# A change to a kernel

A Trainium2 kernel in Tile. Each change is traced through the code before it is run; then its result is given, and at the end why.

## The inputs

From the reference program:

~~~python
D_MODEL = 1024
BATCH = 1
SEQ = 1024
DEPTH = 2
HEAD_DIM = 64
ROT_DIM = HEAD_DIM // 4
ROPE_THETA = 500000.0
A_HEADS = (D_MODEL // 2) // (2 * HEAD_DIM)
B_HEADS = (D_MODEL // 2) // HEAD_DIM
KV_LORA = D_MODEL // 4
IDX_HEADS = 4
IDX_DIM = 64
TOPK_MAX = 256
QBLOCK = 128
C_WIDTH = D_MODEL // 2
CONV_W = 3
POOL_WINDOWS = (2, 4, 8, 16)
POOL_WIDTH = D_MODEL // 2
POOL_GROUP = POOL_WIDTH // len(POOL_WINDOWS)
MEM_LEN = 256
X_HEADS = 4
X_HEAD_DIM = D_MODEL // 8
D_FF = 4 * D_MODEL
EPS = 1e-6
N_EVEN = (DEPTH + 1) // 2
N_ODD = DEPTH // 2
EVEN_SPLITS = (A_HEADS * 2 * HEAD_DIM, A_HEADS * 2 * HEAD_DIM, A_HEADS * 2 * HEAD_DIM,
               B_HEADS * HEAD_DIM, KV_LORA, IDX_HEADS * IDX_DIM, IDX_DIM, IDX_HEADS)
EVEN_IN = sum(EVEN_SPLITS)
ODD_SPLITS = (C_WIDTH, C_WIDTH, C_WIDTH, POOL_WIDTH)
ODD_IN = sum(ODD_SPLITS)
kernel_name = 'hybrid_diff_dsa_conv_pool_trunk'
~~~

## The kernel

This version passes the check below. Parts that the changes do not touch are left out, as marked.

~~~python
from contextlib import ExitStack
import numpy as np
import concourse.bass as bass
import concourse.tile as tile
from concourse import mybir
from concourse.masks import make_identity
F32 = mybir.dt.float32
F32R = mybir.dt.float32r
BF = mybir.dt.bfloat16
I32 = mybir.dt.int32
AF = mybir.ActivationFunctionType
ALU = mybir.AluOpType
AX = mybir.AxisListType
PSUM = bass.MemoryType.PSUM
DRAM = bass.MemoryType.DRAM
P = 128
D = 1024
S = 1024
NC = D // P
NT = S // P
HW_ = 512
EPS = 1e-6
TOPK = 256
NEG = -1e30
BIG = 3.0e38
LAM_INIT = 0.8 - 0.6 * float(np.exp(-0.3 * 0))
INV = [float(v) for v in (np.float32(500000.0) ** (-np.arange(0, 16, 2, dtype=np.float32) / np.float32(16.0))).astype(np.float32)]
# ... lines 28 to 34 stand in the diff
         w_pool, pool_scale, w_out_o, out, dbg=None):
    nc = tc.nc
    act = nc.scalar.activation
    V = nc.vector
    G = nc.gpsimd
    dbg = dbg or {}
    def tap(name, ap):
        if name in dbg:
            nc.sync.dma_start(dbg[name], ap)
    top = ExitStack()
    def pool(name, space=None, st=top, bufs=1):
        kw = {} if space is None else dict(space=space)
        return st.enter_context(tc.tile_pool(name=name, bufs=bufs, **kw))
    cp = pool("const")
    dr = pool("dram", DRAM)
# ... lines 50 to 55 stand in the diff
    G.memset(ones_d, 1.0 / D)
    ones_h = cp.tile([P, P], F32, name="ones_h")
    G.memset(ones_h, 1.0 / P)
    epst = cp.tile([P, 1], F32, name="epst")
    G.memset(epst, EPS)
    grow = cp.tile([P, P], F32, name="grow")
    G.memset(grow, 0.0)
    gat = {}
    row = 0
    for nm, ap in (("g_mix", g_mix), ("g_xattn", g_xattn), ("g_mem", g_mem), ("g_mlp", g_mlp),
                   ("conv_w", conv_w.rearrange("o i c -> (o i) c")), ("pool_scale", pool_scale),
                   ("gq_x", gq_x), ("gk_x", gk_x), ("g_kv_b", g_kv_b), ("g_sub_a", g_sub_a)):
        v = ap.rearrange("l (c p) -> (l c) p", p=P)
        n = v.shape[0]
        nc.scalar.dma_start(grow[row:row + n, :], v)
        gat[nm] = row
        row += n
    gcol = cp.tile([P, P], F32, name="gcol")
# ... lines 74 to 83 stand in the diff
    def zero(o, like):
        V.tensor_scalar(o, like, BIG, 0.0, op0=ALU.is_gt, op1=ALU.mult)
    def mm3(ps, a, b, first, last):
        (aH, aL), (bH, bL) = a, b
        nc.tensor.matmul(ps, aH, bH, start=first, stop=False)
        nc.tensor.matmul(ps, aH, bL, start=False, stop=False)
        nc.tensor.matmul(ps, aL, bH, start=False, stop=last)
    def newton(o, v, y, t, eps):
        V.scalar_tensor_tensor(t, v, eps, y, op0=ALU.add, op1=ALU.mult)
        V.scalar_tensor_tensor(t, t, -0.5, y, op0=ALU.mult, op1=ALU.mult)
        V.scalar_tensor_tensor(o, t, 1.5, y, op0=ALU.add, op1=ALU.mult)
    def rsqrt(o, ms, y, t, scale=1.0):
        if scale != 1.0:
            V.tensor_scalar(ms, ms, scale, None, op0=ALU.mult)
        act(y, ms, AF.Ln, bias=epst)
# ... lines 99 to 116 stand in the diff
    def kcols(w, c0, n):
        return w.rearrange("(c p) n -> p c n", p=P)[:, :, c0:c0 + n]
    att = ExitStack()
    ap_ = pool("att", st=att)
    bias = ap_.tile([P, EOFF[NT]], BF, name="bias")
    fq = ap_.tile([P, NT, 16], F32, name="fq")
    nfq = ap_.tile([P, NT, 16], F32, name="nfq")
    fk = ap_.tile([P, NT, 16], F32, name="fk")
    lam = ap_.tile([P, 1], F32, name="lam")
    tri = ap_.tile([P, 256], BF, name="tri")
    identb = ap_.tile([P, P], BF, name="identb")
    V.tensor_copy(identb, ident)
    G.memset(tri, 0.0)
    G.affine_select(tri[:, :P], tri[:, :P], pattern=[[-1, P]], compare_op=ALU.is_ge, fill=NEG, base=0,
                    channel_multiplier=1)
    G.memset(tri[:, P:], NEG)
    V.tensor_copy(bias[:, 0:256], tri)
    G.memset(bias[:, 256:384], 0.0)
    V.tensor_copy(bias[:, 384:512], tri[:, :P])
    p1 = ExitStack()
    lp = pool("p1", st=p1)
    opp = pool("op1", st=p1)
    psp = pool("ps1", PSUM, st=p1)
    wunit = mk_w(p1, 4)
    def mm(name):
        return psp.tile([P, 512], F32, name=name, tag="mm", bufs=8)
    def op(name):
        return opp.tile([P, HW_], F32R, name=name, tag="op", bufs=32)
    def tmp(name, dt=F32):
        return lp.tile([P, 512], dt, name=name, tag="tmp", bufs=4)
    def sm(name, shape):
        return lp.tile(shape, F32, name=name, tag=name)
    xs = []
    for t in range(NT):
# ... lines 151 to 159 stand in the diff
    ssq = sm("ssq", [P, NT])
    r = sm("r", [P, NT])
    r16 = sm("r16", [P, NT])
# ... lines 163 to 175 stand in the diff
                nc.tensor.transpose(ps[:, i * P:(i + 1) * P], xs[4 * hf + i][:, c * P:(c + 1) * P], ident)
            H, L = op("xgH"), op("xgL")
# ... lines 178 to 213 stand in the diff
        return t_
    gqa = grow_bc(gq_a, 64, "gqa")
    gka = grow_bc(gk_a, 64, "gka")
    gqb = grow_bc(gq_b, 64, "gqb")
    gkb = grow_bc(gk_b, 64, "gkb")
    gki = grow_bc(g_kidx, 64, "gki")
    l1 = grow_bc(lam_q1, 64, "l1", tag="qky", bufs=4)
    l2 = grow_bc(lam_k1, 64, "l2", tag="qky", bufs=4)
    l3 = grow_bc(lam_q2, 64, "l3", tag="qky", bufs=4)
    l4 = grow_bc(lam_k2, 64, "l4", tag="qky", bufs=4)
    le = sm("le", [P, 2])
    V.tensor_mul(l1, l1, l2)
    V.tensor_mul(l3, l3, l4)
    V.tensor_reduce(le[:, 0:1], l1, axis=AX.X, op=ALU.add)
    V.tensor_reduce(le[:, 1:2], l3, axis=AX.X, op=ALU.add)
    act(le, le, AF.Exp)
    V.tensor_sub(lam, le[:, 0:1], le[:, 1:2])
    V.tensor_scalar(lam, lam, LAM_INIT, None, op0=ALU.add)
    def rope(E, v, t0, nt, nh, tag):
        co = cosT[:, t0:t0 + nt, None, :].to_broadcast([P, nt, nh, 8])
        si = sinT[:, t0:t0 + nt, None, :].to_broadcast([P, nt, nh, 8])
        a, b = v[:, :, :, 0:8], v[:, :, :, 8:16]
        sh = [P, nt, nh, 8]
        n = nt * nh * 8
        if n > 64:
            ts_ = [tmp("rp")[:, :n] for i in range(4)]
        else:
            ts_ = [lp.tile([P, n], F32, name=f"rp{i}", tag=f"rp{i}", bufs=2) for i in range(4)]
        ts_ = [z.rearrange("p (a b c) -> p a b c", a=nt, b=nh) for z in ts_]
        E.tensor_mul(ts_[0], a, co)
        E.tensor_mul(ts_[1], b, si)
        E.tensor_mul(ts_[2], b, co)
        E.tensor_mul(ts_[3], a, si)
# ... lines 247 to 474 stand in the diff
                for i in range(2):
                    nc.tensor.transpose(ps[:, (2 * d_ + i) * P:(2 * d_ + i + 1) * P],
                                        mnat[i][:, (c + d_) * P:(c + d_ + 1) * P], ident)
            H, L = op("mH"), op("mL")
            for d_ in range(2):
# ... lines 480 to 487 stand in the diff
            kk = tmp("mkk")[:, :256]
# ... lines 489 to 503 stand in the diff
                    H, L = mo[c]
                    sl = slice(i * P, (i + 1) * P)
                    mm3(ps, (H[:, sl], L[:, sl]), (w[c // 4][0][:, c % 4, :], w[c // 4][1][:, c % 4, :]),
                        c == 0, c == NC - 1)
# ... lines 508 to 513 stand in the diff
    p2 = ExitStack()
    up = pool("p2", st=p2)
    psp2 = pool("ps2", PSUM, st=p2)
    def pm2(name):
        return psp2.tile([P, 512], F32, name=name, tag="mm", bufs=4)
    mix = []
    for u in range(8):
        isA = u < 4
# ... lines 522 to 534 stand in the diff
        G.tensor_sub(qs[:, :, :, 64:128], qv, qs[:, :, :, 0:64].bitcast(F32))
        V.tensor_copy(qs[:, :, :, 128:192], qs[:, :, :, 0:64].bitcast(F32))
        kv_ = kt.rearrange("p t (h e) -> p t h e", h=2)
        G.tensor_mul(kv_, kv_, fk[:, :, 2 * u:2 * u + 2][:, :, :, None].to_broadcast([P, NT, 2, 64]))
        ks = up.tile([P, NT, 2, 128], F32R, name="ks", tag="stk", bufs=1)
        act(ks[:, :, :, 0:64], kv_, AF.Copy)
        G.tensor_sub(ks[:, :, :, 64:128], kv_, ks[:, :, :, 0:64].bitcast(F32))
        qT = up.tile([P, NT, 4, P], F32R, name="qT", tag="qT", bufs=2)
        kT = up.tile([P, 2, S], F32R, name="kT", tag="kT", bufs=2)
        for g in range(4):
            ps = pm2("ktp")
            for c in range(2):
                for i in range(2):
                    nc.tensor.transpose(ps[:, (2 * c + i) * P:(2 * c + i + 1) * P],
                                        ks[:, 2 * g + i, c, :].bitcast(F32), ident)
            V.tensor_copy(kT[:, :, 256 * g:256 * g + 256], ps.rearrange("p (c n) -> p c n", c=2))
        for t in range(NT):
            ps = pm2("qtp")
            for c in range(2):
                for j in range(2):
                    nc.tensor.transpose(ps[:, (2 * c + j) * P:(2 * c + j + 1) * P],
                                        qs[:, t, c, 64 * j:64 * j + 128].bitcast(F32), ident)
            act(qT[:, t].rearrange("p a b -> p (a b)"), ps, AF.Copy)
        if isA:
            vH = up.tile([P, NT, P], F32R, name="vH", tag="vH", bufs=2)
            vL = up.tile([P, NT, P], F32R, name="vL", tag="vL", bufs=2)
            act(vH, vt, AF.Copy)
            G.tensor_sub(vL, vt, vH.bitcast(F32))
        else:
            vH = up.tile([P, NT, 4, 64], F32R, name="vHb", tag="vH", bufs=2)
            vL = up.tile([P, NT, 4, 64], F32R, name="vLb", tag="vL", bufs=2)
            vv = vt.rearrange("p t (h e) -> p t h e", h=2)
# ... lines 567 to 571 left out
        for j in range(4):
            nh = 1 if isA else 2
            PT = []
            for h in range(nh):
                pair = []
                for nm in ("PH", "PL"):
                    t_ = up.tile([P, NT, 256], F32R, name=nm, tag="PT", bufs=4)
# ... lines 579 to 581 left out
            for t in (2 * j, 2 * j + 1):
                ext = EXT[t]
# ... lines 584 to 588 left out
                for c in range(2):
                    ps = psp2.tile([P, 1024], F32, name="lg", tag="lg", bufs=2)
                    for k0 in range(0, ext, 512):
                        kn = min(512, ext - k0)
# ... lines 593 to 604 left out
                    if isA:
                        V.tensor_reduce(mx[:, c:c + 1], ps[:, :ext], axis=AX.X, op=ALU.max)
                        src = ps
                    else:
                        V.tensor_tensor_reduce(pt[:, :ext], ps[:, :ext], bias[:, EOFF[t]:EOFF[t] + ext],
                                               op0=ALU.add, op1=ALU.max, scale=1.0, scalar=-3e38,
                                               accum_out=mx[:, c:c + 1])
                        src = pt
                    hd = 2 * u + c
                    V.tensor_mul(nb[:, c:c + 1], mx[:, c:c + 1], nfq[:, t, hd:hd + 1])
                    act(pt[:, :ext], src[:, :ext], AF.Exp, bias=nb[:, c:c + 1], scale=fq[:, t, hd:hd + 1],
                        accum_out=su[:, c:c + 1])
# ... lines 617 to 631 left out
                for h, pp in enumerate(heads):
                    for k0 in range(0, t + 1, 4):
                        kn = min(4, t + 1 - k0)
# ... lines 635 to 651 left out
            dst = mx_[:, j * 256:(j + 1) * 256]
            if isA:
                sq = up.tile([P, 256], F32, name="asq", tag="asq", bufs=1)
# ... lines 655 to 659 left out
                t2 = up.tile([P, 256], F32, name="at", tag="at", bufs=1)
# ... lines 661 to 672 left out
    wunit = mk_w(top, 4)
    def mm(name):
        return psp3.tile([P, 512], F32, name=name, tag="mm", bufs=8)
    def op(name):
        return opp3.tile([P, HW_], F32R, name=name, tag="op", bufs=32)
    def tmp(name, dt=F32):
        return lp3.tile([P, 512], dt, name=name, tag="tmp", bufs=5)
    hs = [slice(0, HW_), slice(HW_, S)]
    xT = []
    for c in range(NC):
        t_ = xp.tile([P, S], F32, name=f"xT{c}")
        nc.sync.dma_start(t_, xTd[c])
        xT.append(t_)
    class Stage:
# ... lines 687 to 691 left out
        def chunk(self, hf, c):
            src = xT[c][:, hs[hf]]
# ... lines 694 to 721 left out
        for hf in range(2):
# ... lines 723 to 731 left out
    for hf in range(2):
# ... lines 733 to 740 left out
    def cross(l, s, nxt):
        ph = ExitStack()
# ... lines 743 to 753 left out
        scale = float(P) ** -0.5
        wq = [wunit(kcols(wq_x[l], h * P, P), NC, P, "wq") for h in range(4)]
        o = [[None] * 4 for _ in range(2)]
        for hf in range(2):
# ... lines 758 to 774 left out
            PT = [[(op("PH"), op("PL")) for _ in range(2)] for _ in range(4)] if False else None
            PT = [[None, None] for _ in range(4)]
# ... lines 777 to 860 left out
    G.iota(rec, pattern=[[1, 16]], base=1, channel_multiplier=0, allow_small_or_imprecise_dtypes=True)
# ... lines 862 to 867 left out
        for hf in range(2):
# ... lines 869 to 922 left out
        for hf in range(2):
# ... lines 924 to 949 left out
        ps = mm("fin")
# ... lines 951 to 962 left out
def kernel(**inputs):
# ... lines 964 to 967 left out
    for name in _INS:
        a = np.ascontiguousarray(inputs[name])
        arrays[f"in_{name}_dram"] = a
        args.append(nc.dram_tensor(f"in_{name}_dram", a.shape, mybir.dt.from_np(a.dtype), kind="ExternalInput").ap())
    args.append(nc.dram_tensor("out_0_dram", (1, S, D), F32, kind="ExternalOutput").ap())
# ... lines 973 to 976 left out
~~~

## The check

Each version is built for the chip and then run in the instruction-level simulator with its race detector on. The run must end, and the outputs must be finite and agree with the reference within bounds. A version can fail by a data race, a semaphore race, a deadlock, NaN or inf, wrong values, a read of memory that it has not written, or a refusal by the build. The simulator fills memory that was never written with NaN and refuses most reads of bytes that still belong to an earlier tile. Tile gives a tile its slot at its first write; tiles of one tag take their slots in the order in which the code first writes them, while other ready work may be reordered; a deadlock over slots is found when the kernel is built.

## Change 1, to the kernel above

~~~diff
--- before.py
+++ after.py
@@ -28,7 +28,17 @@
 EXT = [max(256, (t + 1) * P) for t in range(NT)]
 EOFF = [sum(EXT[:t]) for t in range(NT + 1)]
 SOFF = [sum(EXT[2:t]) for t in range(2, NT + 1)]
-HALF_PI = float(np.pi / 2)
+def drain(gen):
+    for _ in gen:
+        pass
+def weave(side, filler, each=None):
+    for want in side:
+        want = want if each is None else each
+        while want > 0:
+            v = next(filler, None)
+            if v is None:
+                break
+            want -= v
 def body(tc, x, mem, positions, g_mix, g_xattn, g_mem, g_mlp, wq_x, wkv_x, gq_x, gk_x,
          wo_x, w_up, w_down, w_in_e, gq_a, gk_a, lam_q1, lam_k1, lam_q2, lam_k2,
          g_sub_a, g_kv_b, w_kv_up_b, gq_b, gk_b, g_kidx, w_out_e, w_in_o, conv_w,
@@ -50,6 +60,7 @@
     auxp = pool("aux")
     def aux(name, dt=F32):
         return auxp.tile([P, 1040], dt, name=name, tag="aux", bufs=8)
+    nc.scalar.preload_act_table_set("natural_log_exp_and_others")
     ident = cp.tile([P, P], F32, name="ident")
     make_identity(nc, ident)
     ones_d = cp.tile([P, P], F32, name="ones_d")
@@ -74,10 +85,10 @@
     def gc(nm, i):
         j = gat[nm] + i
         return gcol[:, j:j + 1]
-    def split(src, H, L, scale=None):
+    def split(src, H, L, scale=None, E=None):
         if scale is None:
             act(H, src, AF.Copy)
-            V.tensor_sub(L, src, H.bitcast(F32))
+            (E or V).tensor_sub(L, src, H.bitcast(F32))
         else:
             act(H, src, AF.Copy, scale=scale)
             V.scalar_tensor_tensor(L, src, scale, H.bitcast(F32), op0=ALU.mult, op1=ALU.subtract)
@@ -99,18 +110,16 @@
         act(y, y, AF.Exp, scale=-0.5)
         newton(o, ms, y, t, EPS)
     xTd = dr.tile([NC, P, S], F32, name="xTd")
-    qd = dr.tile([S, D], F32, name="qd")
-    kd = dr.tile([S, D], F32, name="kd")
-    vd = dr.tile([S, D], F32, name="vd")
+    qkvd = dr.tile([S, 8, 3, P], F32, name="qkvd")
     mkvd = dr.tile([2, 2, P, 1024], F32, name="mkvd")
     def mk_w(st, n):
         wp = pool("wp", st=st)
-        def wunit(src, a, b, name):
+        def wunit(src, a, b, name, E=None):
             raw = wp.tile([P, 1024], F32, name=name + "r", tag="wr", bufs=2)
             nc.sync.dma_start(raw[:, :a * b].rearrange("p (a b) -> p a b", a=a), src)
             H = wp.tile([P, 1024], F32R, name=name + "h", tag="wh", bufs=n)
             L = wp.tile([P, 1024], F32R, name=name + "l", tag="wl", bufs=n)
-            split(raw[:, :a * b], H[:, :a * b], L[:, :a * b])
+            split(raw[:, :a * b], H[:, :a * b], L[:, :a * b], E=E)
             return (H[:, :a * b].rearrange("p (a b) -> p a b", a=a),
                     L[:, :a * b].rearrange("p (a b) -> p a b", a=a))
         return wunit
@@ -151,9 +160,9 @@
         xt = aux(f"x{t}")
         nc.sync.dma_start(xt[:, :D], x[0, t * P:(t + 1) * P, :])
         xs.append(xt)
-    widx = []
-    for i, (k0, k1) in enumerate(((0, 3), (3, 6), (6, 8))):
-        widx.append(wunit(kcols(w_in_e[0], 2304, 324)[:, k0:k1, :], k1 - k0, 324, f"wi{i}"))
+        if t == 3:
+            widx = [wunit(kcols(w_in_e[0], 2304, 324)[:, k0:k1, :], k1 - k0, 324, "wi", V)
+                    for k0, k1 in ((0, 3), (3, 6), (6, 8))]
     pg = mm("pg")
     nc.tensor.transpose(pg[:, :P], grow, ident)
     V.tensor_copy(gcol, pg[:, :P])
@@ -163,13 +172,7 @@
     ry = sm("ry", [P, NT])
     rt = sm("rt", [P, NT])
     xg = [[None] * NC for _ in range(2)]
-    for hf in range(2):
-        for t in range(4 * hf, 4 * hf + 4):
-            jk = lp.tile([P, 1024], BF, name="junk", tag="junk", bufs=1)
-            act(jk, xs[t][:, :D], AF.Square, accum_out=ssq[:, t:t + 1])
-        sl = slice(4 * hf, 4 * hf + 4)
-        rsqrt(r[:, sl], ssq[:, sl], ry[:, sl], rt[:, sl], 1.0 / D)
-        V.tensor_scalar(r16[:, sl], r[:, sl], 1.0 / 16.0, None, op0=ALU.mult)
+    def prep_x(hf):
         for c in range(NC):
             ps = mm("xtp")
             for i in range(4):
@@ -178,36 +181,59 @@
             split(ps, H, L, gc("g_mix", c))
             xg[hf][c] = (H, L)
             xc = tmp("xc")
-            V.tensor_copy(xc, ps)
-            nc.scalar.dma_start(xTd[c, :, hf * HW_:(hf + 1) * HW_], xc)
+            if c % 2:
+                V.tensor_copy(xc, ps)
+            else:
+                act(xc, ps, AF.Copy)
+            nc.sync.dma_start(xTd[c, :, hf * HW_:(hf + 1) * HW_], xc)
+            yield 0.5
+    def stat_x(hf):
+        for t in range(4 * hf, 4 * hf + 4):
+            jk = lp.tile([P, 1024], BF, name="junk", tag="junk", bufs=1)
+            act(jk, xs[t][:, :D], AF.Square, accum_out=ssq[:, t:t + 1])
+        sl = slice(4 * hf, 4 * hf + 4)
+        rsqrt(r[:, sl], ssq[:, sl], ry[:, sl], rt[:, sl], 1.0 / D)
+        V.tensor_scalar(r16[:, sl], r[:, sl], 1.0 / 16.0, None, op0=ALU.mult)
+    drain(prep_x(0))
+    stat_x(0)
     cosT = lp.tile([P, NT, 8], F32, name="cosT")
     sinT = lp.tile([P, NT, 8], F32, name="sinT")
     posi = lp.tile([P, NT], I32, name="posi")
     nc.scalar.dma_start(posi, positions.rearrange("o (t p) -> p (o t)", p=P))
     posf = sm("posf", [P, NT])
     V.tensor_copy(posf, posi)
-    ang = sm("ang", [P, NT, 8])
+    ang = lp.tile([P, NT, 8], F32, name="ang", tag="qky", bufs=4)
     for i in range(8):
         V.tensor_scalar(ang[:, :, i], posf, INV[i], None, op0=ALU.mult)
-    nn = sm("nn", [P, NT, 8])
-    rr = sm("rr", [P, NT, 8])
+    nn = lp.tile([P, NT, 8], F32, name="nn", tag="qky", bufs=4)
+    rr = lp.tile([P, NT, 8], F32, name="rr", tag="qky", bufs=4)
     c1, c2 = 6.25, 17.0 / 512.0
     rest = 2 * np.pi - c1 - c2
     c3 = float(np.round(rest * 2 ** 22) / 2 ** 22)
     c4 = float(np.float32(rest - c3))
     MAGIC = 12582912.0
-    for tb, off, ph in ((sinT, 0.0, 0.0), (cosT, 0.25, HALF_PI)):
-        V.tensor_scalar(nn, ang, float(1 / (2 * np.pi)), off, op0=ALU.mult, op1=ALU.add)
-        V.tensor_scalar(nn, nn, MAGIC, None, op0=ALU.add)
-        V.tensor_scalar(nn, nn, MAGIC, None, op0=ALU.subtract)
-        V.scalar_tensor_tensor(rr, nn, -c1, ang, op0=ALU.mult, op1=ALU.add)
-        V.scalar_tensor_tensor(rr, nn, -c2, rr, op0=ALU.mult, op1=ALU.add)
-        V.scalar_tensor_tensor(rr, nn, -c3, rr, op0=ALU.mult, op1=ALU.add)
-        V.scalar_tensor_tensor(rr, nn, -c4, rr, op0=ALU.mult, op1=ALU.add)
-        if ph:
-            V.tensor_scalar(rr, rr, ph, None, op0=ALU.add)
-        V.tensor_scalar(rr, rr, 3.1415925, -3.1415925, op0=ALU.min, op1=ALU.max)
-        act(tb, rr, AF.Sin)
+    V.tensor_scalar(nn, ang, float(1 / (2 * np.pi)), None, op0=ALU.mult)
+    V.tensor_scalar(nn, nn, MAGIC, None, op0=ALU.add)
+    V.tensor_scalar(nn, nn, MAGIC, None, op0=ALU.subtract)
+    for cc, src in ((c1, ang), (c2, rr), (c3, rr), (c4, rr)):
+        V.scalar_tensor_tensor(rr, nn, -cc, src, op0=ALU.mult, op1=ALU.add)
+    V.tensor_scalar(rr, rr, 0.5, None, op0=ALU.mult)
+    r2 = lp.tile([P, NT, 8], F32, name="r2", tag="qky", bufs=4)
+    V.tensor_mul(r2, rr, rr)
+    def horner(o, cs):
+        V.tensor_scalar(o, r2, cs[-1], cs[-2], op0=ALU.mult, op1=ALU.add)
+        for cc in cs[-3::-1]:
+            V.tensor_mul(o, o, r2)
+            V.tensor_scalar(o, o, cc, None, op0=ALU.add)
+    fac = [1.0]
+    for i in range(1, 16):
+        fac.append(fac[-1] * i)
+    horner(nn, [(-1.0) ** i / fac[2 * i + 1] for i in range(7)])
+    V.tensor_mul(nn, nn, rr)
+    horner(rr, [(-1.0) ** i / fac[2 * i] for i in range(8)])
+    V.scalar_tensor_tensor(sinT, nn, 2.0, rr, op0=ALU.mult, op1=ALU.mult)
+    V.scalar_tensor_tensor(cosT, nn, -2.0, nn, op0=ALU.mult, op1=ALU.mult)
+    V.tensor_scalar(cosT, cosT, 1.0, None, op0=ALU.add)
     def grow_bc(ap, n, nm, **kw):
         t_ = lp.tile([P, n], F32, name=nm, **kw)
         nc.scalar.dma_start(t_, ap.to_broadcast([P, n]))
@@ -247,228 +273,310 @@
         E.tensor_sub(a, ts_[0], ts_[1])
         E.tensor_add(b, ts_[2], ts_[3])
     idxs = lp.tile([P, NT, 324], F32, name="idxs")
-    for t in range(NT):
-        ps = mm("pidx")
-        hf, i = divmod(t, 4)
-        for c in range(NC):
-            H, L = xg[hf][c]
-            wH, wL = widx[c // 3]
+    def idx_proj(ts_):
+        for t in ts_:
+            ps = mm("pidx")
+            hf, i = divmod(t, 4)
             sl = slice(i * P, (i + 1) * P)
-            mm3(ps[:, :324], (H[:, sl], L[:, sl]), (wH[:, c % 3, :], wL[:, c % 3, :]), c == 0, c == NC - 1)
-        act(idxs[:, t, :320], ps[:, :320], AF.Copy, scale=r[:, t:t + 1])
-        act(idxs[:, t, 320:324], ps[:, 320:324], AF.Copy, scale=r16[:, t:t + 1])
-    kiv = idxs[:, :, 256:320]
-    ksq = tmp("ksq").rearrange("p (a b) -> p a b", a=NT)
-    act(ksq, kiv, AF.Square)
-    kms = sm("kms", [P, NT])
+            for c in range(NC):
+                H, L = xg[hf][c]
+                wH, wL = widx[c // 3]
+                mm3(ps[:, :324], (H[:, sl], L[:, sl]), (wH[:, c % 3, :], wL[:, c % 3, :]), c == 0, c == NC - 1)
+            act(idxs[:, t, :320], ps[:, :320], AF.Copy, scale=r[:, t:t + 1])
+            act(idxs[:, t, 320:324], ps[:, 320:324], AF.Copy, scale=r16[:, t:t + 1])
+            yield 3.3
+    px = prep_x(1)
+    next(px)
+    weave(px, idx_proj(range(4)), 1.65)
+    stat_x(1)
+    ki_ms = sm("kms", [P, NT])
     kf = sm("kf", [P, NT])
-    V.tensor_reduce(kms, ksq, axis=AX.X, op=ALU.add)
-    rsqrt(kf, kms, ry, rt, 1.0 / 64)
-    V.tensor_mul(kiv, kiv, kf[:, :, None].to_broadcast([P, NT, 64]))
-    V.tensor_mul(kiv, kiv, gki[:, None, :].to_broadcast([P, NT, 64]))
-    rope(V, idxs[:, :, :320].rearrange("p t (h e) -> p t h e", e=64), 0, NT, 5, "i")
-    tap("idxs", idxs)
     kis = aux("kis", F32R)[:, :1024].rearrange("p (t e) -> p t e", t=NT)
-    act(kis[:, :, :64], kiv, AF.Copy)
-    V.tensor_sub(kis[:, :, 64:], kiv, kis[:, :, :64].bitcast(F32))
     kiT = aux("kiT", F32R)
-    for g in range(2):
+    def idx_fin(hf):
+        sl = slice(4 * hf, 4 * hf + 4)
+        kiv = idxs[:, sl, 256:320]
+        ksq = tmp("ksq")[:, :256].rearrange("p (a b) -> p a b", a=4)
+        act(ksq, kiv, AF.Square)
+        V.tensor_reduce(ki_ms[:, sl], ksq, axis=AX.X, op=ALU.add)
+        rsqrt(kf[:, sl], ki_ms[:, sl], ry[:, sl], rt[:, sl], 1.0 / 64)
+        V.tensor_mul(kiv, kiv, kf[:, sl, None].to_broadcast([P, 4, 64]))
+        V.tensor_mul(kiv, kiv, gki[:, None, :].to_broadcast([P, 4, 64]))
+        rope(V, idxs[:, sl, :320].rearrange("p t (h e) -> p t h e", e=64), 4 * hf, 4, 5, "i")
+        act(kis[:, sl, :64], kiv, AF.Copy)
+        V.tensor_sub(kis[:, sl, 64:], kiv, kis[:, sl, :64].bitcast(F32))
+    def kit(hf):
         ps = mm("kitp")
         for i in range(4):
-            nc.tensor.transpose(ps[:, i * P:(i + 1) * P], kis[:, 4 * g + i, :].bitcast(F32), ident)
-        V.tensor_copy(kiT[:, g * 512:(g + 1) * 512], ps)
+            nc.tensor.transpose(ps[:, i * P:(i + 1) * P], kis[:, 4 * hf + i, :].bitcast(F32), ident)
+        V.tensor_copy(kiT[:, hf * 512:(hf + 1) * 512], ps)
+    ip = idx_proj(range(4, 8))
+    next(ip)
+    idx_fin(0)
+    next(ip)
+    next(ip)
+    kit(0)
+    next(ip)
+    idx_fin(1)
+    tap("idxs", idxs)
     isc = lp.tile([P, SOFF[-1]], F32, name="isc")
     def iview(t):
         return isc[:, SOFF[t - 2]:SOFF[t - 2] + EXT[t]]
-    for t in range(2, NT):
-        qs = lp.tile([P, 4, 192], F32R, name="qis", tag="qis", bufs=2)
-        qv = idxs[:, t, :256].rearrange("p (h e) -> p h e", h=4)
-        act(qs[:, :, 0:64], qv, AF.Copy)
-        V.tensor_sub(qs[:, :, 64:128], qv, qs[:, :, 0:64].bitcast(F32))
-        act(qs[:, :, 128:192], qv, AF.Copy)
-        qT = aux("qiT", F32R)
-        for j in range(2):
-            ps = mm("qitp")
-            for h in range(4):
-                nc.tensor.transpose(ps[:, h * P:(h + 1) * P], qs[:, h, 64 * j:64 * j + 128].bitcast(F32), ident)
-            V.tensor_copy(qT[:, j * 512:(j + 1) * 512], ps)
-        ext = EXT[t]
-        for k0 in range(0, ext, 512):
-            kn = min(512, ext - k0)
-            m0 = min(k0, ext - 256) if kn < 256 else k0
-            mn = max(kn, 256)
-            dst = iview(t)[:, k0:k0 + kn]
-            for h in range(4):
-                ps = mm("isc")
-                for j in range(2):
-                    nc.tensor.matmul(ps[:, :mn], qT[:, j * 512 + h * P:j * 512 + (h + 1) * P], kiT[:, m0:m0 + mn],
-                                     start=j == 0, stop=j == 1)
-                rl = tmp("rl")
-                act(rl[:, :kn], ps[:, k0 - m0:k0 - m0 + kn], AF.Relu)
-                wi = idxs[:, t, 320 + h:321 + h]
-                if h == 0:
-                    V.tensor_scalar(dst, rl[:, :kn], wi, None, op0=ALU.mult)
-                else:
-                    V.scalar_tensor_tensor(dst, rl[:, :kn], wi, dst, op0=ALU.mult, op1=ALU.add)
-        dg = iview(t)[:, t * P:(t + 1) * P]
-        G.affine_select(dg, dg, pattern=[[-1, P]], compare_op=ALU.is_ge, fill=-BIG, base=0, channel_multiplier=1)
-    tap("isc", isc)
     NS = NT - 2
-    junk = lp.tile([P, 1024], BF, name="junk", tag="junk", bufs=1)
     cnt = sm("cnt", [P, NS])
     krow = sm("krow", [P, NS])
     sgn = sm("sgn", [P, NS])
     kext = sm("kext", [P, NS])
-    for i in range(NS):
-        G.memset(kext[:, i:i + 1], float(EXT[i + 2] - TOPK + 1 - TOPK))
-        V.tensor_scalar(junk[:, :EXT[i + 2]], iview(i + 2), 0.0, None, op0=ALU.is_ge, op1=ALU.add,
-                        accum_out=cnt[:, i:i + 1])
-    V.tensor_scalar(sgn, cnt, float(TOPK), None, op0=ALU.is_lt)
-    V.tensor_mul(krow, sgn, kext)
-    V.tensor_scalar(krow, krow, float(TOPK), None, op0=ALU.add)
-    V.tensor_scalar(sgn, sgn, -2.0, 1.0, op0=ALU.mult, op1=ALU.add)
-    for i in range(NS):
-        V.tensor_scalar(iview(i + 2), iview(i + 2), sgn[:, i:i + 1], None, op0=ALU.mult)
     bits = lp.tile([P, NS], I32, name="bits")
     cand = lp.tile([P, NS], I32, name="cand")
     keep = lp.tile([P, NS], I32, name="keep")
+    need = sm("need", [P, NS])
+    xthr = sm("xthr", [P, NS])
     G.memset(bits, 0)
-    for b in range(30, -1, -1):
-        V.tensor_scalar(cand, bits, 1 << b, None, op0=ALU.bitwise_or)
+    for i in range(NS):
+        G.memset(kext[:, i:i + 1], float(EXT[i + 2] - TOPK + 1 - TOPK))
+    def jnk():
+        return lp.tile([P, 1024], BF, name="junk", tag="junk", bufs=1)
+    DV = [i for i in range(NS) if i % 2]
+    AC = [i for i in range(NS) if i % 2 == 0]
+    COL = {i: k for k, i in enumerate(DV + AC)}
+    ND = len(DV)
+    jact = lp.tile([P, 896], BF, name="jact")
+    kact = sm("kact", [P, NS])
+    def topk():
+        qTs = {}
+        def q_prep(t):
+            qs = lp.tile([P, 4, 192], F32R, name="qis", tag="qis", bufs=2)
+            qv = idxs[:, t, :256].rearrange("p (h e) -> p h e", h=4)
+            act(qs[:, :, 0:64], qv, AF.Copy)
+            V.tensor_sub(qs[:, :, 64:128], qv, qs[:, :, 0:64].bitcast(F32))
+            act(qs[:, :, 128:192], qv, AF.Copy)
+            qTs[t] = (qs, aux("qiT", F32R))
+        def q_tr(t):
+            qs, qT = qTs[t]
+            for j in range(2):
+                ps = mm("qitp")
+                for h in range(4):
+                    nc.tensor.transpose(ps[:, h * P:(h + 1) * P], qs[:, h, 64 * j:64 * j + 128].bitcast(F32), ident)
+                if j:
+                    V.tensor_copy(qT[:, j * 512:(j + 1) * 512], ps)
+                else:
+                    act(qT[:, j * 512:(j + 1) * 512], ps, AF.Copy)
+        q_prep(2)
+        q_prep(3)
+        yield 1.
+        kit(1)
+        q_tr(2)
+        yield 1.
+        for t in range(2, NT):
+            i = t - 2
+            qs, qT = qTs[t]
+            ext = EXT[t]
+            for k0 in range(0, ext, 512):
+                kn = min(512, ext - k0)
+                m0 = min(k0, ext - 256) if kn < 256 else k0
+                mn = max(kn, 256)
+                dst = iview(t)[:, k0:k0 + kn]
+                for h in range(4):
+                    ps = mm("isc")
+                    for j in range(2):
+                        nc.tensor.matmul(ps[:, :mn], qT[:, j * 512 + h * P:j * 512 + (h + 1) * P],
+                                         kiT[:, m0:m0 + mn], start=j == 0, stop=j == 1)
+                    rl = tmp("rl")
+                    act(rl[:, :kn], ps[:, k0 - m0:k0 - m0 + kn], AF.Relu)
+                    wi = idxs[:, t, 320 + h:321 + h]
+                    if h == 0:
+                        V.tensor_scalar(dst, rl[:, :kn], wi, None, op0=ALU.mult)
+                    else:
+                        V.scalar_tensor_tensor(dst, rl[:, :kn], wi, dst, op0=ALU.mult, op1=ALU.add)
+                    if h == 1 and k0 == 0:
+                        if t + 1 < NT:
+                            q_tr(t + 1)
+                        if t + 2 < NT:
+                            q_prep(t + 2)
+                    yield 0.6
+            dg = iview(t)[:, t * P:(t + 1) * P]
+            G.affine_select(dg, dg, pattern=[[-1, P]], compare_op=ALU.is_ge, fill=-BIG, base=0,
+                            channel_multiplier=1)
+        tap("isc", isc)
+        yield 1.
         for i in range(NS):
-            V.tensor_scalar(junk[:, :EXT[i + 2]], iview(i + 2), cand[:, i:i + 1].bitcast(F32), None,
-                            op0=ALU.is_ge, op1=ALU.add, accum_out=cnt[:, i:i + 1])
-        V.tensor_tensor(keep, cnt, krow, op=ALU.is_ge)
-        V.copy_predicated(bits, keep, cand)
-    thr = bits.bitcast(F32)
-    V.tensor_scalar(krow, sgn, -0.5, 0.5, op0=ALU.mult, op1=ALU.add)
-    need = sm("need", [P, NS])
-    onesr = ap_.tile([P, 1], F32, name="onesr")
-    for i in range(NS):
-        t = i + 2
-        ext = EXT[t]
-        v = iview(t)
-        th = thr[:, i:i + 1]
-        V.tensor_scalar(v, v, sgn[:, i:i + 1], None, op0=ALU.mult)
-    xthr = sm("xthr", [P, NS])
-    V.tensor_mul(xthr, thr, sgn)
-    for i in range(NS):
-        t = i + 2
-        ext = EXT[t]
-        v = iview(t)
-        th = xthr[:, i:i + 1]
-        gt = aux("gt")[:, :ext]
-        eq = aux("eq")[:, :ext]
-        cu = aux("cu")[:, :ext]
-        V.tensor_scalar(gt, v, th, None, op0=ALU.is_gt, op1=ALU.add, accum_out=cnt[:, i:i + 1])
-        V.tensor_scalar(need[:, i:i + 1], cnt[:, i:i + 1], -1.0, float(TOPK), op0=ALU.mult, op1=ALU.add)
-        V.tensor_scalar(eq, v, th, None, op0=ALU.is_equal)
-        V.tensor_tensor_scan(cu, eq, eq, 0.0, op0=ALU.add, op1=ALU.bypass)
-        V.scalar_tensor_tensor(eq, cu, need[:, i:i + 1], eq, op0=ALU.is_le, op1=ALU.mult)
-        V.scalar_tensor_tensor(gt, gt, -1.0, eq, op0=ALU.add, op1=ALU.add)
-        V.tensor_scalar(bias[:, EOFF[t]:EOFF[t] + ext], gt, -NEG, None, op0=ALU.mult)
-    tap("bias", bias)
-    def proj(c0, name, evac):
-        w = [wunit(kcols(w_in_e[0], c0, 256)[:, 4 * i:4 * i + 4, :], 4, 256, name + str(i)) for i in range(2)]
+            c = COL[i]
+            V.tensor_scalar(jnk()[:, :EXT[i + 2]], iview(i + 2), 0.0, None, op0=ALU.is_ge, op1=ALU.add,
+                            accum_out=cnt[:, c:c + 1])
+            G.memset(kext[:, c:c + 1], float(EXT[i + 2] - 2 * TOPK + 1))
+            G.memset(kact[:, c:c + 1], float(EXT[i + 2] + 1))
+            yield 1.
+        V.tensor_scalar(sgn, cnt, float(TOPK), None, op0=ALU.is_lt)
+        V.tensor_mul(krow, sgn, kext)
+        V.tensor_scalar(krow, krow, float(TOPK), None, op0=ALU.add)
+        V.tensor_scalar(sgn, sgn, -2.0, 1.0, op0=ALU.mult, op1=ALU.add)
+        V.scalar_tensor_tensor(kact, krow, -2.0, kact, op0=ALU.mult, op1=ALU.add)
+        for i in range(NS):
+            c = COL[i]
+            E = G if i % 2 else V
+            E.tensor_scalar(iview(i + 2), iview(i + 2), sgn[:, c:c + 1], 1.0, op0=ALU.mult, op1=ALU.mult)
+            yield 0.6
+        for b in range(30, -1, -1):
+            V.tensor_scalar(cand, bits, 1 << b, None, op0=ALU.bitwise_or)
+            cf_ = cand.bitcast(F32)
+            for i in AC:
+                c = COL[i]
+                act(jact[:, :EXT[i + 2]], iview(i + 2), AF.Sign, scale=-1.0, bias=cf_[:, c:c + 1],
+                    accum_out=cnt[:, c:c + 1])
+            for i in DV:
+                c = COL[i]
+                V.tensor_scalar(jnk()[:, :EXT[i + 2]], iview(i + 2), cf_[:, c:c + 1], None,
+                                op0=ALU.is_ge, op1=ALU.add, accum_out=cnt[:, c:c + 1])
+            yield 3.2
+            V.tensor_tensor(keep[:, :ND], cnt[:, :ND], krow[:, :ND], op=ALU.is_ge)
+            V.tensor_tensor(keep[:, ND:], cnt[:, ND:], kact[:, ND:], op=ALU.is_le)
+            V.copy_predicated(bits, keep, cand)
+        thr = bits.bitcast(F32)
+        for i in AC:
+            c = COL[i]
+            t = i + 2
+            ext = EXT[t]
+            far = aux("far")[:, :ext]
+            V.tensor_scalar(far, iview(t), thr[:, c:c + 1], BIG, op0=ALU.is_lt, op1=ALU.mult)
+            V.tensor_tensor_reduce(far, far, iview(t), op0=ALU.add, op1=ALU.min, scale=1.0, scalar=BIG,
+                                   accum_out=xthr[:, c:c + 1])
+            yield 1.5
+        V.tensor_copy(xthr[:, :ND], thr[:, :ND])
+        V.tensor_mul(xthr, xthr, sgn)
+        for i in range(NS):
+            t = i + 2
+            c = COL[i]
+            ext = EXT[t]
+            v = iview(t)
+            E = G if i % 2 else V
+            E.tensor_scalar(v, v, sgn[:, c:c + 1], 1.0, op0=ALU.mult, op1=ALU.mult)
+            yield 0.6
+        for i in range(NS):
+            t = i + 2
+            c = COL[i]
+            ext = EXT[t]
+            v = iview(t)
+            th = xthr[:, c:c + 1]
+            gt = aux("gt")[:, :ext]
+            eq = aux("eq")[:, :ext]
+            cu = aux("cu")[:, :ext]
+            V.tensor_scalar(gt, v, th, None, op0=ALU.is_gt, op1=ALU.add, accum_out=cnt[:, c:c + 1])
+            V.tensor_scalar(eq, v, th, None, op0=ALU.is_equal)
+            V.tensor_tensor_scan(cu, eq, eq, 0.0, op0=ALU.add, op1=ALU.bypass)
+            yield 1.5
+            V.tensor_scalar(need[:, c:c + 1], cnt[:, c:c + 1], -1.0, float(TOPK), op0=ALU.mult, op1=ALU.add)
+            V.scalar_tensor_tensor(eq, cu, need[:, c:c + 1], eq, op0=ALU.is_le, op1=ALU.mult)
+            V.scalar_tensor_tensor(gt, gt, -1.0, eq, op0=ALU.add, op1=ALU.add)
+            yield 1.5
+            act(bias[:, EOFF[t]:EOFF[t] + ext], gt, AF.Copy, scale=-NEG)
+            yield 0.5
+        tap("bias", bias)
+    def w_in(c0, name):
+        return lambda: [wunit(kcols(w_in_e[0], c0, 256)[:, 4 * i:4 * i + 4, :], 4, 256, name, G) for i in range(2)]
+    def proj(w, name, evac):
         for t in range(NT):
             hf, i = divmod(t, 4)
             sl = slice(i * P, (i + 1) * P)
-            ps = mm(name + "p")[:, :256]
+            ps = mm(name)[:, :256]
             for c in range(NC):
                 H, L = xg[hf][c]
                 wH, wL = w[c // 4]
                 mm3(ps, (H[:, sl], L[:, sl]), (wH[:, c % 4, :], wL[:, c % 4, :]), c == 0, c == NC - 1)
             evac(ps, t)
+            yield 2.6
     my = sm("my", [P, NT, 4])
     mt = sm("mt", [P, NT, 4])
     mf = sm("mf", [P, NT, 4])
-    def qk_block(mmf, g, dst, tabs, h0, scl, name):
-        ms = lp.tile([P, NT, 4], F32, name="msq", tag="msq", bufs=2)
-        def evac(ps, t):
-            pv = ps.rearrange("p (h e) -> p h e", h=4)
-            sq = lp.tile([P, 4, 64], F32, name="sq", tag="sq", bufs=2)
-            if scl:
-                act(sq, pv, AF.Square, scale=r[:, t:t + 1])
-            else:
-                act(sq, pv, AF.Square)
-            V.tensor_reduce(ms[:, t, :], sq, axis=AX.X, op=ALU.add)
-            y = lp.tile([P, 4, 64], F32, name="qky", tag="qky", bufs=4)
-            V.tensor_mul(y, pv, g[:, None, :].to_broadcast([P, 4, 64]))
-            rope(G, y[:, None, :, :], t, 1, 4, "q")
-            nc.scalar.dma_start(dst[t * P:(t + 1) * P, h0 * 64:h0 * 64 + 256],
-                                y.rearrange("p h e -> p (h e)"))
-        mmf(evac)
-        rsqrt(mf, ms, my, mt, 1.0 / 64)
-        for tab, k in tabs:
-            if scl:
-                V.scalar_tensor_tensor(tab[:, :, h0:h0 + 4], mf, k, r[:, :, None].to_broadcast([P, NT, 4]),
-                                       op0=ALU.mult, op1=ALU.mult)
-            else:
-                V.tensor_scalar(tab[:, :, h0:h0 + 4], mf, k, None, op0=ALU.mult)
-    def v_evac(c0, scl):
-        def evac(ps, t):
-            y = lp.tile([P, 256], F32, name="vy", tag="qky", bufs=4)
-            if scl:
-                act(y, ps, AF.Copy, scale=r[:, t:t + 1])
-            else:
-                act(y, ps, AF.Copy)
-            nc.scalar.dma_start(vd[t * P:(t + 1) * P, c0:c0 + 256], y)
-        return evac
-    QT = [(fq, 0.125), (nfq, -0.125)]
-    KT = [(fk, 1.0)]
-    for u in range(2):
-        qk_block(lambda ev: proj(u * 256, f"qa{u}", ev), gqa, qd, QT, 4 * u, True, f"qa{u}")
-        qk_block(lambda ev: proj(512 + u * 256, f"ka{u}", ev), gka, kd, KT, 4 * u, True, f"ka{u}")
-        proj(1024 + u * 256, f"va{u}", v_evac(256 * u, True))
-    ckH = [aux(f"ckH{i}", F32R) for i in range(2)]
-    ckL = [aux(f"ckL{i}", F32R) for i in range(2)]
+    def qk_block(mmf, g, j, tabs, h0, scl):
+        def run(w):
+            ms = lp.tile([P, NT, 4], F32, name="msq", tag="msq", bufs=2)
+            def evac(ps, t):
+                pv = ps.rearrange("p (h e) -> p h e", h=4)
+                sq = lp.tile([P, 4, 64], F32, name="sq", tag="sq", bufs=2)
+                if scl:
+                    act(sq, pv, AF.Square, scale=r[:, t:t + 1])
+                else:
+                    act(sq, pv, AF.Square)
+                y = lp.tile([P, 4, 64], F32, name="qky", tag="qky", bufs=4)
+                V.tensor_mul(y, pv, g[:, None, :].to_broadcast([P, 4, 64]))
+                V.tensor_reduce(ms[:, t, :], sq, axis=AX.X, op=ALU.add)
+                rope(G, y[:, None, :, :], t, 1, 4, "q")
+                nc.scalar.dma_start(qkvd[t * P:(t + 1) * P, h0 // 2:h0 // 2 + 2, j, :],
+                                    y.rearrange("p (a b) e -> p a (b e)", a=2))
+            yield from mmf(w, evac)
+            rsqrt(mf, ms, my, mt, 1.0 / 64)
+            for tab, k in tabs:
+                if scl:
+                    V.scalar_tensor_tensor(tab[:, :, h0:h0 + 4], mf, k, r[:, :, None].to_broadcast([P, NT, 4]),
+                                           op0=ALU.mult, op1=ALU.mult)
+                else:
+                    V.tensor_scalar(tab[:, :, h0:h0 + 4], mf, k, None, op0=ALU.mult)
+        return run
+    def v_block(mmf, u0, scl):
+        def run(w):
+            def evac(ps, t):
+                y = lp.tile([P, 256], F32, name="vy", tag="qky", bufs=4)
+                if scl:
+                    act(y, ps, AF.Copy, scale=r[:, t:t + 1])
+                else:
+                    act(y, ps, AF.Copy)
+                nc.scalar.dma_start(qkvd[t * P:(t + 1) * P, u0:u0 + 2, 2, :],
+                                    y.rearrange("p (a b) -> p a b", a=2))
+            yield from mmf(w, evac)
+        return run
     cms = sm("cms", [P, NT])
     cf = sm("cf", [P, NT])
     cy = sm("cy", [P, NT])
     ct = sm("ct", [P, NT])
-    def ck_evac(ps, t):
-        ck = lp.tile([P, 256], F32, name="ck", tag="ck", bufs=2)
-        act(ck, ps, AF.Copy, scale=r[:, t:t + 1])
-        jk = lp.tile([P, 256], F32, name="ckj", tag="sq", bufs=2)
-        act(jk, ck, AF.Square, accum_out=cms[:, t:t + 1])
-        sl = slice(t, t + 1)
-        rsqrt(cf[:, sl], cms[:, sl], cy[:, sl], ct[:, sl], 1.0 / 256)
-        V.tensor_scalar(ck, ck, cf[:, sl], None, op0=ALU.mult)
-        ps2 = mm("cktp")
-        for j in range(2):
-            nc.tensor.transpose(ps2[:, j * P:(j + 1) * P], ck[:, j * P:(j + 1) * P], ident)
-        for j in range(2):
-            split(ps2[:, j * P:(j + 1) * P], ckH[j][:, t * P:(t + 1) * P],
-                  ckL[j][:, t * P:(t + 1) * P], gc("g_kv_b", j))
-    proj(2048, "ck", ck_evac)
-    for u in range(2):
-        qk_block(lambda ev: proj(1536 + u * 256, f"qb{u}", ev), gqb, qd, QT, 8 + 4 * u, True, f"qb{u}")
-    def kvproj(c0, name):
-        def f(evac):
-            w = wunit(w_kv_up_b[0].rearrange("(c p) n -> p c n", p=P)[:, :, c0:c0 + 256], 2, 256, name)
-            for t in range(NT):
-                sl = slice(t * P, (t + 1) * P)
-                ps = mm(name + "p")[:, :256]
-                for j in range(2):
-                    mm3(ps, (ckH[j][:, sl], ckL[j][:, sl]),
-                        (w[0][:, j, :], w[1][:, j, :]), j == 0, j == 1)
-                evac(ps, t)
-        return f
-    for u in range(2):
-        qk_block(kvproj(u * 256, f"kb{u}"), gkb, kd, KT, 8 + 4 * u, False, f"kb{u}")
-        kvproj(512 + u * 256, f"vb{u}")(v_evac(512 + 256 * u, False))
+    ckT = []
+    def ck_block(w):
+        ckT.extend([(aux(f"ckH{i}", F32R), aux(f"ckL{i}", F32R)) for i in range(2)])
+        todo = []
+        def ck_tr():
+            t, ck = todo.pop(0)
+            ps2 = mm("cktp")
+            for j in range(2):
+                nc.tensor.transpose(ps2[:, j * P:(j + 1) * P], ck[:, j * P:(j + 1) * P], ident)
+            for j in range(2):
+                split(ps2[:, j * P:(j + 1) * P], ckT[j][0][:, t * P:(t + 1) * P],
+                      ckT[j][1][:, t * P:(t + 1) * P], gc("g_kv_b", j))
+        def evac(ps, t):
+            ck = lp.tile([P, 256], F32, name="ck", tag="ck", bufs=2)
+            act(ck, ps, AF.Copy, scale=r[:, t:t + 1])
+            jk = lp.tile([P, 256], F32, name="ckj", tag="sq", bufs=2)
+            act(jk, ck, AF.Square, accum_out=cms[:, t:t + 1])
+            sl = slice(t, t + 1)
+            rsqrt(cf[:, sl], cms[:, sl], cy[:, sl], ct[:, sl], 1.0 / 256)
+            V.tensor_scalar(ck, ck, cf[:, sl], None, op0=ALU.mult)
+            todo.append((t, ck))
+            if t:
+                ck_tr()
+        yield from proj(w, "pck", evac)
+        ck_tr()
+    def w_kv(c0, name):
+        return lambda: wunit(w_kv_up_b[0].rearrange("(c p) n -> p c n", p=P)[:, :, c0:c0 + 256], 2, 256, name, G)
+    def kvproj(w, evac):
+        for t in range(NT):
+            sl = slice(t * P, (t + 1) * P)
+            ps = mm("pkv")[:, :256]
+            for j in range(2):
+                mm3(ps, (ckT[j][0][:, sl], ckT[j][1][:, sl]), (w[0][:, j, :], w[1][:, j, :]), j == 0, j == 1)
+            evac(ps, t)
+            yield 0.65
     mnat = []
-    for i in range(2):
-        mt_ = aux(f"mem{i}")
-        nc.sync.dma_start(mt_[:, :D], mem[0, i * P:(i + 1) * P, :])
-        jk = lp.tile([P, 1024], BF, name="junk", tag="junk", bufs=1)
-        act(jk, mt_[:, :D], AF.Square, accum_out=cms[:, i:i + 1])
-        mnat.append(mt_)
-    rsqrt(cf[:, 0:2], cms[:, 0:2], cy[:, 0:2], ct[:, 0:2], 1.0 / D)
-    for i in range(2):
-        V.tensor_scalar(mnat[i][:, :D], mnat[i][:, :D], cf[:, i:i + 1], None, op0=ALU.mult)
-    for l in range(2):
-        mo = []
+    def mem_load():
+        for i in range(2):
+            mt_ = aux(f"mem{i}")
+            nc.sync.dma_start(mt_[:, :D], mem[0, i * P:(i + 1) * P, :])
+            act(jnk(), mt_[:, :D], AF.Square, accum_out=cms[:, i:i + 1])
+            mnat.append(mt_)
+        rsqrt(cf[:, 0:2], cms[:, 0:2], cy[:, 0:2], ct[:, 0:2], 1.0 / D)
+        for i in range(2):
+            V.tensor_scalar(mnat[i][:, :D], mnat[i][:, :D], cf[:, i:i + 1], None, op0=ALU.mult)
+    mos = [[], []]
+    def mem_tr(l):
+        mo = mos[l]
         for c in range(0, NC, 2):
             ps = mm("memtp")
             for d_ in range(2):
@@ -480,8 +588,18 @@
                 s_ = slice(256 * d_, 256 * d_ + 256)
                 split(ps[:, s_], H[:, s_], L[:, s_], gc("g_mem", l * NC + c + d_))
                 mo.append((H[:, s_], L[:, s_]))
-        for h in range(4):
-            w = wunit(kcols(wkv_x[l], h * P, P), NC, P, "wk")
+    def w_mk(l, h):
+        return lambda: wunit(kcols(wkv_x[l], h * P, P), NC, P, "wk", G)
+    def w_mv(l, n):
+        return lambda: [wunit(kcols(wkv_x[l], 512 + n * 256, 256)[:, 4 * i:4 * i + 4, :], 4, 256, "wv", G)
+                        for i in range(2)]
+    mtail = []
+    def mk_block(l, h):
+        def run(w):
+            if h == 0 and l == 0:
+                mem_load()
+                mem_tr(0)
+            mo = mos[l]
             ps = mm("mk")[:, :256]
             for c in range(NC):
                 mm3(ps, (w[0][:, c, :], w[1][:, c, :]), mo[c], c == 0, c == NC - 1)
@@ -489,15 +607,26 @@
             sq = tmp("mks")[:, :256]
             act(kk, ps, AF.Copy)
             act(sq, ps, AF.Square)
-            pm = mm("mkm")[:, :256]
-            nc.tensor.matmul(pm, ones_h, sq, start=True, stop=True)
-            y = tmp("mky")[:, :256]
-            t2 = tmp("mkt")[:, :256]
-            rsqrt(sq, pm, y, t2)
-            V.scalar_tensor_tensor(kk, kk, gc("gk_x", l), sq, op0=ALU.mult, op1=ALU.mult)
-            nc.scalar.dma_start(mkvd[l, 0, :, h * 256:(h + 1) * 256], kk)
-        for n in range(2):
-            w = [wunit(kcols(wkv_x[l], 512 + n * 256, 256)[:, 4 * i:4 * i + 4, :], 4, 256, "wv") for i in range(2)]
+            def tail():
+                pm = mm("mkm")[:, :256]
+                nc.tensor.matmul(pm, ones_h, sq, start=True, stop=True)
+                y = tmp("mky")[:, :256]
+                t2 = tmp("mkt")[:, :256]
+                rsqrt(sq, pm, y, t2)
+                V.scalar_tensor_tensor(kk, kk, gc("gk_x", l), sq, op0=ALU.mult, op1=ALU.mult)
+                nc.scalar.dma_start(mkvd[l, 0, :, h * 256:(h + 1) * 256], kk)
+            while mtail:
+                mtail.pop(0)()
+            mtail.append(tail)
+            yield 2.6
+        return run
+    def mv_block(l, n):
+        def run(w):
+            while mtail:
+                mtail.pop(0)()
+            if n == 1 and l == 0:
+                mem_tr(1)
+            mo = mos[l]
             for i in range(2):
                 ps = mm("mv")[:, :256]
                 for c in range(NC):
@@ -508,6 +637,37 @@
                 vv = tmp("mvv")[:, :256]
                 act(vv, ps, AF.Copy)
                 nc.scalar.dma_start(mkvd[l, 1, :, i * 512 + n * 256:i * 512 + (n + 1) * 256], vv)
+                yield 2.6
+        return run
+    QT = [(fq, 0.125), (nfq, -0.125)]
+    KT = [(fk, 1.0)]
+    def pj(name):
+        return lambda w, ev: proj(w, name, ev)
+    blocks = []
+    for u in range(2):
+        blocks += [(w_in(u * 256, "qa"), qk_block(pj("pqa"), gqa, 0, QT, 4 * u, True)),
+                   (w_in(512 + u * 256, "ka"), qk_block(pj("pka"), gka, 1, KT, 4 * u, True)),
+                   (w_in(1024 + u * 256, "va"), v_block(pj("pva"), 2 * u, True))]
+    blocks += [(w_in(2048, "ck"), ck_block)]
+    for u in range(2):
+        blocks += [(w_in(1536 + u * 256, "qb"), qk_block(pj("pqb"), gqb, 0, QT, 8 + 4 * u, True))]
+    for u in range(2):
+        blocks += [(w_kv(u * 256, "kb"), qk_block(kvproj, gkb, 1, KT, 8 + 4 * u, False)),
+                   (w_kv(512 + u * 256, "vb"), v_block(kvproj, 4 + 2 * u, False))]
+    for l in range(2):
+        blocks += [(w_mk(l, h), mk_block(l, h)) for h in range(4)]
+        blocks += [(w_mv(l, n), mv_block(l, n)) for n in range(2)]
+    def all_blocks():
+        w = blocks[0][0]()
+        for n, (_, run) in enumerate(blocks):
+            nw = blocks[n + 1][0]() if n + 1 < len(blocks) else None
+            yield from run(w)
+            w = nw
+    ab = all_blocks()
+    weave(topk(), ab)
+    drain(ab)
+    while mtail:
+        mtail.pop(0)()
     tap("fq", fq)
     tap("fk", fk)
     p1.close()
@@ -522,13 +682,13 @@
         mx_ = aux(f"mix{u}")
         mix.append(mx_)
         cs = slice(u * P, (u + 1) * P)
-        def tok(src, nm):
+        def tok(j, nm):
             t_ = up.tile([P, NT, P], F32, name=nm, tag="tok", bufs=2)
-            nc.sync.dma_start(t_, src[:, cs].rearrange("(t p) e -> p t e", p=P))
+            nc.sync.dma_start(t_, qkvd[:, u, j, :].rearrange("(t p) e -> p t e", p=P))
             return t_
-        qt = tok(qd, "qt")
-        kt = tok(kd, "kt")
-        vt = tok(vd, "vt")
+        qt = tok(0, "qt")
+        kt = tok(1, "kt")
+        vt = tok(2, "vt")
         qs = up.tile([P, NT, 2, 192], F32R, name="qs", tag="stg", bufs=1)
         qv = qt.rearrange("p t (h e) -> p t h e", h=2)
         act(qs[:, :, :, 0:64], qv, AF.Copy)
~~~

### Trace

1. The diff, in order.
- Helpers `drain` and `weave`; `HALF_PI` goes.
- Activation-table preload; `split` and `wunit` take an engine `E`.
- `qd`, `kd`, `vd` become `qkvd` [S, 8, 3, P].
- `widx` is loaded at t == 3 (tags `wr`, `wh`, `wl`).
- `prep_x` and `stat_x` replace the x loop.
- Sine and cosine by polynomial; `ang`, `nn`, `rr`, `r2` on tag `qky`.
- Index projection by halves (`idx_proj`, `idx_fin`, `kit`).
- Top-k becomes a generator, with counts split between ScalarE and VectorE (`jact`, `kact`, `COL`).
- Projections become `blocks`, with weights loaded one block ahead.
- `ck_tr` and the memory-key `tail` are deferred (tags `ck`, `tmp`, `mm`).
- Phase 2 reads `qkvd`.

2. `weave(px, idx_proj(range(4)), 1.65)`: `next(px)` runs chunk 0 of half 1, then each further chunk subtracts 3.3 from 1.65, so one `pidx` tile is made per trip. Seven trips remain for four tiles, and all four finish. They read `xg[0]`, filled by `drain(prep_x(0))`, and `r[:, 0:4]`, filled by `stat_x(0)`. Then `ip` makes t = 4..7 with four `next` calls, after `stat_x(1)`. `idx_fin(1)` follows the fourth. Each read follows its writer in the code.

3. Polynomial: r2 = (angle/2)². `horner(nn, 7 terms)` times `rr` gives sin(h), and `horner(rr, 8 terms)` gives cos(h). sinT = 2·sin·cos and cosT = 1 − 2·sin². With |h| ≤ π/2 the series are long enough. `rr` is overwritten only after `nn` has used it. Four `qky` slots hold `ang`, `nn`, `rr`, `r2`; all are dead before `l1`..`l4` need them.

4. Weight slots: `wh` and `wl` have n = 4. `widx` holds three. `w = blocks[0][0]()` runs at the first `next(ab)`, after every `idx_proj` has been traced, so the three are released. In a middle trip, a `va` block holds 2 and the prefetch of `ck` holds 2, which makes 4. `mk` blocks hold 1 + 1 or 1 + 2. Last trip: `nw` is None. The limit of four is met without excess.

5. `aux`, 8 slots: `xs` holds 8, all dead after `prep_x(1)` and `stat_x(1)`. Then `kis` and `kiT` join, with `qiT` at most two live. `ckT` holds 4 and `gt`, `eq`, `cu` 3, making 7. `mem0` and `mem1` start in the first mk block, after `vb` has read `ckT` for the last time. `op`: 32 slots of `xg`, last read by the second `qb` block; `mH` and `mL` come later. No block needs a ninth or a thirty-third live tile.

6. `qis`, bufs 2: `q_prep(2)` and `q_prep(3)` fill both. At t = 2, `q_tr(3)` precedes `q_prep(4)`, and `qs(2)` was last read in `q_tr(2)`. At t = 5, `q_prep(7)` takes the slot of `qs(5)`, already transposed. `ck`, bufs 2: at t = 1, ck0 and ck1 are live, `ck_tr()` consumes ck0, and ck2 can follow. Both close.

7. SBUF bytes per partition in phase 1, small tiles rounded to 32.
- const 5·512 + 32 + 64 (`rec`) = 2656; aux 8·4160 = 33280; op 65536; wp 10·4096 = 40960.
- att: 9472 + 1536 + 32 + 512 + 256 = 11808.
- lp: tmp 8192, five statistics 160, cosT and sinT 512, posi and posf 64, qky 4096, five gains 1280, le 32, rp 1024, idxs 10368, kms and kf 64, isc 16896, qis 6144, junk 2048, ten top-k columns 320, jact 1792, my, mt and mf 384, msq 256, sq 2048, ck 2048, four c-columns 128 = 57856.

Total 212096. The Trainium skill's SBUF page gives about 208 KiB usable, so about 700 bytes are left. Growth is +1024 (jact, kact) +768 less, since `ang`, `nn`, `rr` and `onesr` went.

8. Correction to step 7: net growth is 1792 + 32 − 768 − 32 = 1024; the total stands.

9. Operands on GpSimd: `E.tensor_scalar(iview(...))`, `wunit(..., G)` and `rope(G, y...)` all touch SBUF only, so its lack of a PSUM port is not met. The Trainium skill does not say whether `Sign` shares the preloaded set; a missing set is normally loaded before the activation.

10. Top-k count: Sign of (cand − v) sums to less − greater. With ext = less + greater + equal, the test `cnt <= ext + 1 − 2k` admits greater + equal ≥ k when at most one value equals cand. A tie at the candidate may shift `bits`; `far` then snaps to the smallest value ≥ thr. Nothing fails on ordinary values.

11. The deferred tail. `def tmp` of phase 1 is `tag="tmp", bufs=4`, untouched by the diff. Block (l=0, h=0): `kk = tmp("mkk")` and `sq = tmp("mks")` are written by `act(kk, ps, AF.Copy)` and `act(sq, ps, AF.Square)`. `mtail` is empty, the tail is queued, and the block yields. Live: kk0, sq0 (2 slots).

12. Block (0, 1): kk1 and sq1 are written. Live: kk0, sq0, kk1, sq1, all 4 slots. Only then does `while mtail: mtail.pop(0)()` run tail 0. It takes `y = tmp("mky")` and `t2 = tmp("mkt")`. In `rsqrt(sq, pm, y, t2)` with scale 1.0, the first write is `act(y, ms, AF.Ln, bias=epst)`, the fifth tile of the tag.

13. Can any of the four be released before that write? sq0 is rewritten by `newton(o, ...)` at the end of the same rsqrt, which reads y. kk0 is read by `V.scalar_tensor_tensor(kk, kk, gc("gk_x", l), sq, ...)` and by the DMA to `mkvd`, both after sq0 is final. kk1 and sq1 are read by tail 1, which runs in block (0, 2) after kk2 and sq2, themselves later tiles of the tag. So y waits on kk0 or sq0, which wait on y, or on kk1 or sq1, which wait on tiles behind y.

14. Could reordering place y before kk1? Tiles of one tag get their first writes in code order, and both activations of block 1 stand before the `while`. Could the closure share kk and sq between blocks? `kk` and `sq` are locals of each `run` call, so tail 0 keeps kk0 and sq0. The removed code ran the tail within one iteration: kk, sq, y, t2, exactly 4. `mv_block` flushes first, with kk, sq, y, t2 = 4, and closes. The mk to mk transition does not.

15. `qkvd` indices: `h0 // 2` = 0, 2, 4, 6 and `u0` = 0, 2, 4, 6, so eight units are written in j = 0, 1, 2. `tok(0..2)` reads the same names and units. Covered.

16. Weighing: one fault, independent of schedule: six `tmp` tiles are wanted where four exist, and it is found when slots are given at build. The narrow SBUF sum fits on the printed tiles. The forecast is a deadlock over the `tmp` slots in the second memory-key block.

Verdict before the run: it deadlocks (chance of passing: 4 in 100).

### Result

The version deadlocked.

~~~text
DeadlockException: Deadlock detected!
Tile mky_5015 (needed by I-5017, InstActivation from kernel.py::109) is waiting for a slot of tag 'tmp' of pool 'p1' (bufs=4); all of that tag's slots are held by mkk_4961, mkk_5009, mks_4962, mks_5010.
Tile wkh_5229 (needed by I-5231, InstActivation from kernel.py::90) is waiting for a slot of tag 'wh' of pool 'wp' (bufs=4); all of that tag's slots are held by wvh_5085, wvh_5091, wvh_5137, wvh_5143.
Tile wkr_5394 (needed by I-5395, InstDMACopy from kernel.py::119) is waiting for a slot of tag 'wr' of pool 'wp' (bufs=2); all of that tag's slots are held by wkr_5227, wkr_5346.
If the tiles on a line above must be live at the same time, raise bufs= for their tag or give some of them another tag.
  line 1133, in kernel: with tile.TileContext(nc) as tc:
~~~

## Trying a fix

Steps 11 to 13 found this fault: mky_5015 is y of tail 0; mkk_4961 and mks_4962 are kk0 and sq0; mkk_5009 and mks_5010 are kk1 and sq1. Flushing before the new pair's first writes removes the cycle; the wh and wr lines likely report weights stalled behind it.

~~~diff
--- before.py
+++ after.py
@@ -604,4 +604,6 @@
             for c in range(NC):
                 mm3(ps, (w[0][:, c, :], w[1][:, c, :]), mo[c], c == 0, c == NC - 1)
+            while mtail:
+                mtail.pop(0)()
             kk = tmp("mkk")[:, :256]
             sq = tmp("mks")[:, :256]
@@ -616,6 +618,4 @@
                 V.scalar_tensor_tensor(kk, kk, gc("gk_x", l), sq, op0=ALU.mult, op1=ALU.mult)
                 nc.scalar.dma_start(mkvd[l, 0, :, h * 256:(h + 1) * 256], kk)
-            while mtail:
-                mtail.pop(0)()
             mtail.append(tail)
             yield 2.6
~~~

Each tail now holds kk, sq, y and t2, exactly four tmp slots, and from one mk block to the next it still follows the next block's key matmuls. No space is added, so about 700 bytes remain. The chief hidden risk is in top-k: for a masked score, far holds BIG and adding -BIG gives 0, which can pull xthr to 0 where sgn is 1. Wrong values would then show; otherwise the repair should pass. Chance of passing: 72 in 100.

The patched version gave wrong values.

~~~text
output 0 (1, 1024, 1024): relative error 4.729e-01 (under 2e-2 is asked for); farthest at (0, 839, 113): -23.339359283447266 for 38.703392028808594
~~~

### A second try, on top of the first

The build now ends, so the tmp deadlock is gone; a fault hidden behind it shows as relative error 4.729e-01. The message names no line; the likely source is the new far step for t = 2, 4 and 6. In a row with sgn 1, a masked score is -BIG, below thr, so far becomes BIG and the add gives BIG - BIG = 0. The min then returns 0 instead of the smallest score at or above thr, and xthr is 0. Every positive score passes is_gt, need can go negative, and more than TOPK keys stay. The farthest row, 839, lies in tile 6, though later layers also mix rows. A repair must keep masked scores large in far: 3.2e38 leaves 2e37 and is still finite. VectorE's columns copy thr and need nothing.

~~~diff
--- before.py
+++ after.py
@@ -439,5 +439,5 @@
             ext = EXT[t]
             far = aux("far")[:, :ext]
-            V.tensor_scalar(far, iview(t), thr[:, c:c + 1], BIG, op0=ALU.is_lt, op1=ALU.mult)
+            V.tensor_scalar(far, iview(t), thr[:, c:c + 1], 3.2e38, op0=ALU.is_lt, op1=ALU.mult)
             V.tensor_tensor_reduce(far, far, iview(t), op0=ALU.add, op1=ALU.min, scale=1.0, scalar=BIG,
                                    accum_out=xthr[:, c:c + 1])
~~~

A masked score under thr now gives 2e37, above ordinary scores, while scores at or above thr are still added to 0 and stay exact. With sgn -1 the masked score is +BIG and is not below thr, so nothing overflows. No tile, slot or ordering changes. The remaining risk is a different numerical fault elsewhere, such as the Sign counts with ties; the recount of tables, heads and memory blocks found none. Chance of passing: 83 in 100.

The patched version passed the check.

The last run confirms that 3.2e38 clears the wrong values; the first confirmed the flush, since the deadlock ended. No tie case was tested alone, and the patched version was not run on a chip. Both patches cure their faults. The flush gives up writing the next `kk` and `sq` before the previous tail; its key matmuls still come first.

## Why change 1 failed

The rule for the deadlock comes from the message and the stated Tile rules: a tag has `bufs` slots, and its tiles are first written in code order. A tile deferred past the next pair's first writes cannot take a slot that the pair's own later tail must free. The base kernel gave each head the same four `tmp` tiles but ran the whole normalisation inside one iteration, so four slots were enough.

The second rule is arithmetic: a sentinel that is added to data must not cancel a mask constant of the opposite sign. `far` is meant to push every score below `thr` out of the minimum, which fails for a score filled with exactly `-BIG`. Before the change no such sum existed: `xthr` was `thr` times `sgn` for every column, so the mask took part in comparisons and a sign flip alone.

On a chip. The build stops while the instructions are being ordered, so no program exists and nothing reaches a chip.

The trace in hindsight. Steps 11 to 14 decided the deadlock and hold. Step 10 is false: "`far` then snaps to the smallest value ≥ thr. Nothing fails on ordinary values." The first patched build ran with relative error 4.729e-01, and changing the sentinel alone brought a pass. Step 16's "one fault" is therefore false as well. Step 7's "Growth is +1024 (jact, kact)" is also false: those two add 1792 + 32 = 1824; step 8 gives the right net, 1024. The total 212096 recounts correctly. The patched version adds no tile, and its pass settles the space question for the build and the sign counts for the checked inputs. Step 9 leaves the table set unresolved, and the pass shows no fault from it in the simulator.

To carry over. When part of a loop body is deferred into the next iteration, count per tag the tiles held by both iterations plus those the deferred part first writes, and compare the sum with `bufs`. When a mask constant and a sentinel can meet in a sum, compute that sum and see that it still lies on the side that the sentinel is meant to hold.
